# A change to a kernel

A Trainium2 kernel in Tile. Each change is traced through the code before it is run; then its result is given, and at the end why.

## The inputs

From the reference program:

~~~python
D_MODEL = 1024
BATCH = 1
SEQ = 1024
DEPTH = 2
CHUNK = 64
EPS = 1e-6
N_A = DEPTH // 2
N_B = DEPTH - N_A
A_CHUNK = 128
A_DFF = 2 * D_MODEL
A_GROUPS = 8
A_GROUP_DIM = A_DFF // A_GROUPS
B_HEADS = 16
B_HEAD_DIM = D_MODEL // B_HEADS
N_LEFT_CHUNKS = 8
BAND = (N_LEFT_CHUNKS + 1) * CHUNK
MAX_REL = 256
ATTN_SCALE = B_HEAD_DIM ** -0.5
NEG_INF = -1e30
FFN_HIDDEN = -(-8 * D_MODEL // (3 * 256)) * 256
kernel_name = "yoco_gmlp_chunked_relbias_attention_trunk"
_drawn_inputs = setup_inputs
def setup_inputs(seed: int = 0) -> dict:
    key = jax.random.key(seed)
    ks = jax.random.split(key, 18)
    return {
        "x": _normal(ks[0], (BATCH, SEQ, D_MODEL), 1.0),
        "a_norm": 1.0 + _normal(ks[1], (N_A, D_MODEL), 0.02),
        "a_w_in": _normal(ks[2], (N_A, D_MODEL, 2 * A_DFF), D_MODEL ** -0.5),
        "a_sgu_norm": 1.0 + _normal(ks[3], (N_A, A_DFF), 0.02),
        "a_w_spatial": _normal(ks[4], (N_A, A_GROUPS, A_CHUNK, A_CHUNK), A_CHUNK ** -0.5),
        "a_b_spatial": 1.0 + _normal(ks[5], (N_A, A_GROUPS, A_CHUNK), 0.1),
        "a_w_out": _normal(ks[6], (N_A, A_DFF, D_MODEL), A_DFF ** -0.5),
        "kv_norm": 1.0 + _normal(ks[7], (D_MODEL,), 0.02),
        "w_kv": _normal(ks[8], (D_MODEL, 2 * D_MODEL), D_MODEL ** -0.5),
        "b_norm": 1.0 + _normal(ks[9], (N_B, D_MODEL), 0.02),
        "b_w_q": _normal(ks[10], (N_B, D_MODEL, D_MODEL), D_MODEL ** -0.5),
        "b_rel_bias": _normal(ks[11], (N_B, B_HEADS, 2 * MAX_REL + 1), 0.1),
        "b_w_o": _normal(ks[12], (N_B, D_MODEL, D_MODEL), D_MODEL ** -0.5),
        "ffn_norm": 1.0 + _normal(ks[13], (DEPTH, D_MODEL), 0.02),
        "ffn_w_gate_up": _normal(ks[14], (DEPTH, D_MODEL, 2 * FFN_HIDDEN), D_MODEL ** -0.5),
        "ffn_w_down": _normal(ks[15], (DEPTH, FFN_HIDDEN, D_MODEL), FFN_HIDDEN ** -0.5),
        "final_norm": 1.0 + _normal(ks[16], (D_MODEL,), 0.02),
    }
def setup_inputs(seed=0):
    import zlib
    import numpy as np
    out = dict(_drawn_inputs(seed))
    spreads = {}
    factors = {'a_norm': 2.826,
     'a_sgu_norm': 6.062,
     'kv_norm': 8.0,
     'b_norm': 8.0,
     'b_rel_bias': 8.0,
     'ffn_norm': 3.338,
     'final_norm': 2.857}
    for name, (base, spread) in spreads.items():
        noise = np.random.default_rng([zlib.crc32(name.encode()), seed]).standard_normal(out[name].shape)
        drawn = base * np.exp(spread * noise) if base else spread * noise
        out[name] = __import__('jax').numpy.asarray(drawn.astype(out[name].dtype))
    for name, factor in factors.items():
        out[name] = (out[name] * factor).astype(out[name].dtype)
    return out
~~~

## The kernel

This version passes the check below. Parts that the changes do not touch are left out, as marked.

~~~python
from contextlib import ExitStack
import numpy as np
import concourse.bass as bass
import concourse.tile as tile
from concourse import mybir
from concourse.masks import make_identity
F32 = mybir.dt.float32
F32R = mybir.dt.float32r
I32 = mybir.dt.int32
AF = mybir.ActivationFunctionType
ALU = mybir.AluOpType
P = 128
D = 1024
S = 1024
KT = D // P
NTB = S // P
DFF_A = 2048
GA = 8
FF = 2816
FT = FF // P
NH = 16
HD = 64
NPAIR = NH // 2
WIN = 640
EPS = 1e-6
BIG = 3.0e38
MASK = 1.0e30
PBUFS = 4
FILL = 0.95
LAG = 2
HALF = (slice(0, 512), slice(512, 1024))
G_A, G_F0, G_F1, G_KV, G_B, G_FIN, G_SGU = 0, 8, 16, 24, 32, 40, 48
def _bc_mid(ap, n):
    return ap.rearrange("p (o c) -> p o c", o=1).broadcast_to([ap.shape[0], n, ap.shape[1]])
def _bc_last(ap, n):
    return ap.rearrange("p (c o) -> p c o", o=1).broadcast_to([ap.shape[0], ap.shape[1], n])
class Trunk:
    def __init__(self, tc, a, ctx):
        self.tc, self.nc, self.a, self.ctx = tc, tc.nc, a, ctx
        nc = self.nc
        cp = self.const = ctx.enter_context(tc.tile_pool(name="const", bufs=1))
        self.gv = cp.tile([P, 64], F32, name="gv")
        nc.sync.dma_start(self.gv, a["gv"])
        self.ident = cp.tile([P, P], F32, name="ident")
        make_identity(nc, self.ident)
        self.ones = cp.tile([P, P], F32, name="ones")
        nc.vector.memset(self.ones, 1.0)
        warm = cp.tile([P, 1], F32, name="warm")
        nc.scalar.activation(warm, self.ones[:, 0:1], AF.Gelu)
        self.rstdv = cp.tile([P, NTB], F32, name="rstdv")
        self.ss = cp.tile([P, NTB, 4], F32, name="ss")
        self.sst = cp.tile([P, NTB], F32, name="sst")
        for name in ("ms", "nt", "fr"):
            for _ in range(2):
                cp.tile([P, NTB], F32, name=name, bufs=2)
        cp.tile([P, NTB], F32, name="rstd")
        cp.tile([P, S], F32, name="rbc")
        cp.tile([P, 32], F32, name="pad")
        self.hp = ctx.enter_context(tc.tile_pool(name="h", bufs=1))
        self.wp = ctx.enter_context(tc.tile_pool(name="w", bufs=1))
# ... lines 61 to 63 left out
        self.NW = 4
    def pool(self, stack, name, bufs, psum=False, dram=False):
        kw = {}
        if psum:
            kw["space"] = bass.MemoryType.PSUM
        if dram:
            kw["space"] = bass.MemoryType.DRAM
        else:
            kw["reuse_waits"] = "tile"
        return stack.enter_context(self.tc.tile_pool(name=name, bufs=bufs, **kw))
    def prep_w(self, parts=1):
        nc = self.nc
        if self.wnext >= len(self.wlist):
            return
        src, gain = self.wlist[self.wnext]
        self.wnext += 1
        raw = self.wp.tile([P, 1024], F32, name="wraw", bufs=2)
        w = 1024 // parts
        for i in range(parts):
            nc.sync.dma_start(raw[:, i * w:(i + 1) * w], src[:, i * w:(i + 1) * w])
        if gain is not None:
            r3 = raw.rearrange("p (k c) -> p k c", k=KT)
            nc.gpsimd.tensor_tensor(r3, r3, _bc_last(self.gv[:, gain:gain + KT], P), ALU.mult)
        hi = self.wp.tile([P, 1024], F32R, name="whi", bufs=self.NW)
        lo = self.wp.tile([P, 1024], F32R, name="wlo", bufs=self.NW)
        for i in range(parts):
            c = slice(i * w, (i + 1) * w)
            self.split(hi[:, c], lo[:, c], raw[:, c])
        self.wq.append((hi, lo))
    def take_w(self):
        return self.wq.pop(0)
    def split(self, hi, lo, src):
        self.nc.scalar.copy(hi, src)
        self.nc.vector.tensor_tensor(lo, src, hi.bitcast(F32), ALU.subtract)
    def h_tiles(self, k):
        hi = self.hp.tile([P, S], F32R, name=f"hhi{k}")
        lo = self.hp.tile([P, S], F32R, name=f"hlo{k}")
        return hi, lo
    def scaled_split(self, x_t, k, gain):
        nc = self.nc
        hi, lo = self.h_tiles(k)
        if gain is None:
            self.split(hi, lo, x_t)
        else:
            g = self.gv[:, gain + k:gain + k + 1]
            nc.scalar.activation(hi, x_t, AF.Copy, scale=g)
            nc.vector.scalar_tensor_tensor(lo, x_t, g, hi.bitcast(F32), ALU.mult, ALU.subtract)
        return hi, lo
    def square_add(self, pool, acc, src, first, eng=None):
        nc = self.nc
        eng = eng or nc.gpsimd
        for o in range(0, src.shape[1], 512):
            w = min(512, src.shape[1] - o)
            c = slice(o, o + w)
            if first:
                nc.scalar.activation(acc[:, c], src[:, c], AF.Square)
            else:
                sq = pool.tile([P, w], F32, name="sq", bufs=2)
                nc.scalar.activation(sq, src[:, c], AF.Square)
                eng.tensor_tensor(acc[:, c], acc[:, c], sq, ALU.add)
    def square_back(self, pool, acc, src, first):
        nc = self.nc
        for c in HALF:
            sq = acc[:, c] if first else pool.tile([P, 512], F32, name="sq", bufs=2)
            nc.sync.dma_start(sq, src[:, c])
            nc.scalar.activation(sq, sq, AF.Square)
            if not first:
                nc.vector.tensor_tensor(acc[:, c], acc[:, c], sq, ALU.add)
    def rsqrt(self, pool, out, total, n):
        nc = self.nc
        w = out.shape[1]
        ms = self.const.tile([P, w], F32, name="ms", bufs=2)
        nc.vector.tensor_scalar(ms, total, 1.0 / n, EPS, ALU.mult, ALU.add)
        nc.vector.tensor_scalar(out.bitcast(I32), ms.bitcast(I32), -0.5, float(0x5F3759DF), ALU.mult, ALU.add)
        t = self.const.tile([P, w], F32, name="nt", bufs=2)
        for _ in range(3):
            nc.vector.tensor_tensor(t, ms, out, ALU.mult)
            nc.vector.scalar_tensor_tensor(t, t, -0.5, out, ALU.mult, ALU.mult)
            nc.vector.scalar_tensor_tensor(out, t, 1.5, out, ALU.add, ALU.mult)
    def stats(self, pool, st, acc, rstd):
        nc = self.nc
        w = acc.shape[1] // P
        for n in range(w):
            nc.tensor.matmul(st[:, n:n + 1], acc[:, n * P:(n + 1) * P], self.ones[:, 0:1], start=True, stop=True)
        self.rsqrt(pool, rstd, st[:, 0:w], D)
    def broadcast(self, pool, bc, rstd, out, tag=None):
        nc = self.nc
        w = rstd.shape[1]
        tag, bufs = tag or ("dg", 1)
        dg = pool.tile([P, w * P], F32, name="dg", tag=tag, bufs=bufs)
        nc.vector.tensor_tensor(
            dg.rearrange("p (n t) -> p n t", n=w), _bc_mid(self.ident, w), _bc_last(rstd, P), ALU.mult
        )
        nc.tensor.matmul(bc[:, 0:w * P], self.ones, dg, start=True, stop=True)
        if out is not None:
            nc.scalar.copy(out, bc[:, 0:w * P])
    def norm_input(self, pool, acc, x, gain):
        h = []
        for d in range(KT):
            h.append(self.scaled_split(x[d], d, gain))
        for d in range(KT):
            self.square_add(pool, acc, x[d], d == 0, self.nc.vector)
        return h
    def mm_cols(self, ps, w, h, kts=None):
        nc = self.nc
        whi, wlo = w
# ... lines 170 to 179 left out
    def mm_rows(self, psum, name, ws, ys, x, d, t):
        nc = self.nc
        last = len(ws) - 1
        ps = psum.tile([P, 512], F32, name=name)
        o = ps[:, 0:t.stop - t.start]
        c = slice(d * P, (d + 1) * P)
        for j, ((whi, wlo), (yhi, ylo)) in enumerate(zip(ws, ys)):
            for i, (wt, yt) in enumerate(((whi, yhi), (whi, ylo), (wlo, yhi))):
                nc.tensor.matmul(o, wt[:, c], yt[:, t], start=(j == 0 and i == 0), stop=(j == last and i == 2))
        nc.vector.tensor_tensor(x[d][:, t], x[d][:, t], o, ALU.add)
    def rows_all(self, psum, name, ws, ys, x):
        for d in range(KT):
            for s in range(2):
                self.mm_rows(psum, name, ws, ys, x, d, HALF[s])
    def run(self, stop=None):
# ... lines 195 to 211 left out
        with ExitStack() as xs:
            self.ps8 = self.pool(xs, "ps8", 8, psum=True)
            xp = self.pool(xs, "x", 1)
            x = [xp.tile([P, S], F32, name=f"x{d}") for d in range(KT)]
# ... lines 216 to 221 left out
            acc = self.const.tile([P, S], F32, name="rbc")
            h = self.norm_input(xp, acc, x, None)
            xr = self.pool(self.ctx, "xdram", 1, dram=True).tile([KT, P, S], F32, name="xr")
# ... lines 225 to 232 left out
    def dump(self, x):
        for d in range(KT):
            self.nc.sync.dma_start(self.a["out"][d], x[d])
    def mixer_a(self, x, xp):
        nc, a = self.nc, self.a
        with ExitStack() as st:
            dp = self.pool(st, "vdram", 1, dram=True)
            vd = dp.tile([GA, P, NTB, 256], F32, name="vd")
            cp = self.pool(st, "acst", 1)
            bbc = cp.tile([P, GA * P], F32, name="bbc")
            rstd = self.const.tile([P, NTB], F32, name="rstd")
            rstdv, ss = self.rstdv, self.ss
            psum = self.ps8
            wsr = cp.tile([P, GA, 2, P], F32R, name="wsr")
            acc = self.const.tile([P, S], F32, name="rbc")
            def bank():
                return psum.tile([P, 512], F32, name="ps")
            with ExitStack() as sv:
                tp = self.pool(sv, "avt", 1)
                ws = tp.tile([P, GA * P], F32, name="ws")
                h = [self.h_tiles(k) for k in range(KT)]
                def load_x(d, s):
                    t = HALF[s]
                    xt = x[d][:, t]
                    nc.scalar.dma_start(xt, a["xT"][d][:, t])
                    g = self.gv[:, G_A + d:G_A + d + 1]
                    hi, lo = h[d][0][:, t], h[d][1][:, t]
                    nc.scalar.activation(hi, xt, AF.Copy, scale=g)
                    nc.vector.scalar_tensor_tensor(lo, xt, g, hi.bitcast(F32), ALU.mult, ALU.subtract)
                    self.square_add(xp, acc[:, t], xt, d == 0)
# ... lines 263 to 270 left out
                for fb in range(4):
                    for half in range(2):
# ... lines 273 to 289 left out
                        for tt in range(4):
                            n = half * 4 + tt
                            vt = tp.tile([P, 512], F32, name="vt", bufs=4)
                            nc.scalar.activation(vt, ps[tt], AF.Gelu, scale=rstd[:, n:n + 1])
                            vsq = tp.tile([P, 512], F32, name="vsq", bufs=2)
# ... lines 295 to 298 left out
                        if fb == 0 and half == 1:
                            rbc = self.const.tile([P, S], F32, name="rbc")
# ... lines 301 to 310 left out
            with ExitStack() as su:
# ... lines 312 to 314 left out
                def prep_v(c, hf):
                    g, co = c // 2, (c % 2) * P
                    vr = up.tile([P, 4, P], F32, name="vr", bufs=2)
                    nc.sync.dma_start(vr, vd[g, :, hf * 4:hf * 4 + 4, co:co + P])
                    nc.vector.tensor_tensor(vr, vr, _bc_last(rstdv[:, hf * 4:hf * 4 + 4], P), ALU.mult)
                    vhi = up.tile([P, 4, P], F32R, name="vhi", bufs=2)
                    vlo = up.tile([P, 4, P], F32R, name="vlo", bufs=2)
                    self.split(vhi, vlo, vr)
                    vt[c, hf] = (vhi, vlo)
                def mix(c, n):
                    g, hf, m = c // 2, n // 4, n % 4
                    if n % 4 == 0:
                        pm["t"] = up.tile([P, 512], F32, name="mt", tag="t2", bufs=3)
# ... lines 328 to 344 left out
                    if hf == 0:
                        yt[c] = (yp.tile([P, S], F32R, name="yhi", bufs=3), yp.tile([P, S], F32R, name="ylo", bufs=3))
# ... lines 347 to 350 left out
                def do_u(c):
# ... lines 352 to 358 left out
                    u = up.tile([P, S], F32, name="u", bufs=2)
                    for s in range(2):
                        t = up.tile([P, 512], F32, name="ua", tag="t2", bufs=3)
# ... lines 362 to 383 left out
    def rows_late(self, psum, ws, ys, x, tok=HALF, done=None):
        nc = self.nc
        units = [(d, t) for t in tok for d in range(KT)] if done else [(d, t) for d in range(KT) for t in tok]
        for b in range(0, len(units), 8):
            us = units[b:b + 8]
            ps = [psum.tile([P, 512], F32, name="ps") for _ in us]
# ... lines 390 to 400 left out
    def ffn_slots(self, st, layer):
        hx = self.pool(st, f"hx{layer}", 1)
        hx.tile([P, 512], F32, name="pad")
        if layer == 0:
            tags = [(self.hp, f"hhi{i}") for i in range(8)] + [(self.hp, f"hlo{i}") for i in range(8)]
            tags += [(hx, f"hx_{i}") for i in range(12)]
        else:
            tags = [(hx, f"hx_{i}") for i in range(20)] + [(self.hp, f"hlo{i}") for i in range(8)]
        self.hx = hx
        self.slots = tags
    def slot(self, j, name, dtype=F32R):
        pool, tag = self.slots[j]
        return pool.tile([P, S], dtype, name=name, tag=tag)
    def scratch(self, name, dtype=F32):
        return self.hx.tile([P, S], dtype, name=name, tag="scr", bufs=3)
    def quad_load(self, layer, f):
        nc = self.nc
        raw = []
        for name in ("wg", "wup"):
            r = self.wp.tile([P, 1024], F32, name="wraw", bufs=2)
            nc.sync.dma_start(r, self.a[f"{name}{layer}"][f])
            raw.append(r)
        return {"raw": raw}
    def quad_places(self, q, keys):
        for k in keys:
            q[k] = (self.wp.tile([P, 1024], F32R, name="whi", bufs=self.NW),
                    self.wp.tile([P, 1024], F32R, name="wlo", bufs=self.NW))
    def quad_split(self, q, place, keys, src):
        hi, lo = q[place]
        w = src.shape[1]
        self.split(hi[:, 0:w], lo[:, 0:w], src)
        for i, k in enumerate(keys):
            q[k] = (hi[:, i * 512:(i + 1) * 512], lo[:, i * 512:(i + 1) * 512])
    def quad_sum12(self, q, s12):
        nc = self.nc
        g, u = q["raw"]
        q["s12"] = s12
        nc.gpsimd.tensor_tensor(s12[:, HALF[0]], u[:, HALF[0]], u[:, HALF[1]], ALU.add)
        nc.gpsimd.tensor_tensor(s12[:, HALF[1]], s12[:, HALF[0]], g[:, HALF[0]], ALU.subtract)
    def quad_sum34(self, q, s34):
        nc = self.nc
        g, u = q["raw"]
        q["s34"] = s34
        nc.gpsimd.tensor_tensor(s34[:, HALF[0]], g[:, HALF[0]], u[:, HALF[0]], ALU.subtract)
        nc.gpsimd.tensor_tensor(s34[:, HALF[1]], g[:, HALF[1]], q["s12"][:, HALF[1]], ALU.subtract)
    def quad_s12(self, q):
        if "s12" not in q:
            self.quad_sum12(q, self.scratch("s12"))
        self.quad_split(q, "S12", ("S1", "S2"), q["s12"])
    def quad_s34(self, q):
        if "s34" not in q:
            self.quad_sum34(q, self.scratch("s34"))
        self.quad_split(q, "S34", ("S3", "S4"), q["s34"])
    def quad_a(self, q):
        self.quad_split(q, "A", ("A11", "A12"), q["raw"][0])
    def quad_a22(self, q):
        self.quad_split(q, "AA", ("A22",), q["raw"][1][:, HALF[1]])
    QUAD = ("S12", "S34", "A", "AA")
    def down_load(self, layer, k):
        nc = self.nc
        src = self.a[f"wds{layer}"][k]
        r1 = self.wp.tile([P, 1024], F32, name="wraw", bufs=2)
        nc.sync.dma_start(r1, src)
        r2 = self.scratch(f"r2_{k}")
        nc.sync.dma_start(r2[:, 512:768], src[:, 768:1024])
        a11, a12, a21, a22 = (r1[:, c:c + 256] for c in (0, 256, 512, 768))
        TT = nc.gpsimd.tensor_tensor
        TT(r2[:, 0:256], a11, a21, ALU.subtract)
        TT(a21, a21, r2[:, 512:768], ALU.add)
        TT(a22, a21, a11, ALU.subtract)
        TT(r2[:, 256:512], a12, a22, ALU.subtract)
        return {"r1": r1, "r2": r2, "g": k // 4, "j": k % 4}
    def down_t1(self, q):
        hi = self.wp.tile([P, 1024], F32R, name="whi", bufs=self.NW)
        lo = self.wp.tile([P, 1024], F32R, name="wlo", bufs=self.NW)
        self.split(hi, lo, q.pop("r1"))
        for i, k in enumerate(("A11", "A12", "S1", "S2")):
            q[k] = (hi[:, i * 256:(i + 1) * 256], lo[:, i * 256:(i + 1) * 256])
    def down_t2(self, q):
        hi = self.wp.tile([P, 1024], F32R, name="whi", bufs=self.NW)
        lo = self.wp.tile([P, 1024], F32R, name="wlo", bufs=self.NW)
        self.split(hi[:, 0:768], lo[:, 0:768], q.pop("r2")[:, 0:768])
        for i, k in enumerate(("S3", "S4", "A22")):
            q[k] = (hi[:, i * 256:(i + 1) * 256], lo[:, i * 256:(i + 1) * 256])
    def b_plain(self, B, i, xe, xo, ge, go):
        nc = self.nc
        for (x_t, g, r, j) in ((xe, ge, 1, 0), (xo, go, 2, 8)):
            hi, lo = self.slot(j + i, f"b{r}h_{i}"), self.slot(j + 4 + i, f"b{r}l_{i}")
            nc.scalar.activation(hi, x_t, AF.Copy, scale=g)
            nc.vector.scalar_tensor_tensor(lo, x_t, g, hi.bitcast(F32), ALU.mult, ALU.subtract)
            for c in range(2):
                B[f"B{r}{c + 1}", i] = (hi[:, HALF[c]], lo[:, HALF[c]])
    def b_sums(self, B, i, xe, xo, ge, go):
        nc = self.nc
        t1, t2 = HALF
        e, t = self.scratch(f"e{i}"), self.scratch(f"t{i}")
        th, tl, t4 = (self.slot(j + i, f"b{k}_{i}") for k, j in (("th", 16), ("tl", 20), ("t4", 24)))
        stt = nc.vector.scalar_tensor_tensor
        nc.scalar.activation(e, xe, AF.Copy, scale=ge)
        nc.vector.tensor_tensor(t[:, t1], e[:, t2], e[:, t1], ALU.subtract)
        stt(t[:, t2], xo[:, t2], go, t[:, t1], ALU.mult, ALU.subtract)
        stt(e[:, t1], xo[:, t1], go, t[:, t2], ALU.mult, ALU.subtract)
        self.split(th, tl, t)
        self.split(t4[:, t1], t4[:, t2], e[:, t1])
        B["T1", i], B["T2", i] = ((th[:, c], tl[:, c]) for c in HALF)
        B["T4", i] = (t4[:, t1], t4[:, t2])
    def b_sum3(self, B, i, xe, xo, ge, go):
        nc = self.nc
        e = self.scratch(f"f{i}")[:, HALF[0]]
        nc.scalar.activation(e, xe[:, HALF[1]], AF.Copy, scale=ge)
        hi, lo = B["T3", i] = B["B12", i]
        nc.vector.scalar_tensor_tensor(e, xo[:, HALF[1]], go, e, ALU.mult, ALU.subtract)
        self.split(hi, lo, e)
    def product(self, ps, A, B, pairs, start, stop, goes_on=False):
        nc = self.nc
        (ahi, alo), key = A, B[0]
        for i in pairs:
            c = slice(i * P, (i + 1) * P)
            bhi, blo = B[1][key, i]
            for n, (w, h) in enumerate(((ahi, bhi), (ahi, blo), (alo, bhi))):
                nc.tensor.matmul(ps, w[:, c], h, start=(start and i == pairs[0] and n == 0),
                                 stop=(stop and i == pairs[-1] and n == 2), skip_group_check=goes_on)
    def ffn(self, x, layer, sqp):
        nc, a = self.nc, self.a
        with ExitStack() as st:
            psum = self.ps8 if layer == 0 else self.pool(st, "psF", 8, psum=True)
            dp = self.pool(st, f"fdram{layer}", 1, dram=True)
            xd = dp.tile([KT, P, S], F32, name="xd")
            yd = dp.tile([FT, P, S], F32, name="yd")
            td = dp.tile([(FT - 6) // 2, 7, P, S], F32, name="td")
            self.ffn_slots(st, layer)
            acc = self.const.tile([P, S], F32, name="rbc")
            rstd = self.const.tile([P, NTB], F32, name="rstd")
            gain = (G_F0, G_F1)[layer]
            xt = list(x)
            def xplace(d, name, dtype=F32):
                if layer == 0:
                    return sqp.tile([P, S], dtype, name=name, tag=f"x{d}")
                return self.hp.tile([P, S], dtype, name=name, tag=f"hhi{d}")
            def bank():
                return psum.tile([P, 512], F32, name="ps")
            gains = [self.gv[:, gain + d:gain + d + 1] for d in range(KT)]
            q0 = self.quad_load(layer, 0)
            self.quad_places(q0, ("G", "U"))
            self.quad_split(q0, "G", ("A11", "A12"), q0["raw"][0])
            self.quad_split(q0, "U", ("A21", "A22"), q0["raw"][1])
            q = self.quad_load(layer, 1)
            self.quad_sum12(q, self.slot(22, "s12_1", F32))
            self.quad_sum34(q, self.slot(23, "s34_1", F32))
            B = {}
            for i in range(4):
                for d in (2 * i, 2 * i + 1):
                    nc.sync.dma_start(xd[d], x[d])
                self.b_plain(B, i, x[2 * i], x[2 * i + 1], gains[2 * i], gains[2 * i + 1])
            add, mul, sub = ALU.add, ALU.mult, ALU.subtract
            TT = nc.vector.tensor_tensor
            t1, t2 = HALF
            def outs(f):
                places = (0, 1, 4 if f == 1 else 6, (3, 5, 7)[f % 3])
                return [xplace(j, f"{n}{f}") for j, n in zip(places, ("ac", "bu", "gg", "yy"))]
            ys = {}
            def y_parts(f):
                p = (f - 2) // 2
                ye, yo = ys.pop(f), ys.pop(f + 1)
                t = self.scratch(f"ty{f}")
                def out(n, y, place):
                    hi = xplace(place, f"yh{f}_{n}", F32R)
                    nc.scalar.copy(hi, y)
                    lo = y.bitcast(F32R)
                    TT(lo, y, hi.bitcast(F32), sub)
                    nc.sync.dma_start(td[p, 2 * n], hi.bitcast(F32))
                    nc.sync.dma_start(td[p, 2 * n + 1], y)
                def t12():
                    TT(t[:, t1], ye[:, t2], ye[:, t1], sub)
                    TT(t[:, t2], yo[:, t2], t[:, t1], sub)
                yield t12
                def t34():
                    TT(ye[:, t2], yo[:, t2], ye[:, t2], sub)
                    t4 = xplace(4, f"yt{f}", F32R)
                    r = t4[:, t2].bitcast(F32)
                    TT(r, yo[:, t1], t[:, t2], sub)
                    nc.scalar.copy(t4[:, t1], r)
                    TT(t4[:, t2], r, t4[:, t1].bitcast(F32), sub)
                    nc.sync.dma_start(td[p, 6], t4.bitcast(F32))
                yield t34
                yield lambda: out(1, yo, 2)
                yield lambda: out(0, ye, 4)
                yield lambda: out(2, t, 2)
            def gate(o, s, src):
                TT(o[2][:, HALF[s]], src, rbc[:, HALF[s]], mul)
                nc.scalar.activation(o[2][:, HALF[s]], o[2][:, HALF[s]], AF.Silu)
            def up(o, s, other, eng=None):
                y = o[3][:, HALF[s]]
                TT(y, y, rbc[:, HALF[s]], mul)
                TT(y, y, o[2][:, HALF[s]], mul)
            c11, c12, c21, c22 = (bank() for _ in range(4))
            self.quad_places(q, self.QUAD)
            def plain(m, banks):
                for i in range(4):
                    for r in "12":
                        for n, ps in enumerate(banks):
                            self.product(ps, q0[f"A{m}{r}"], (f"B{r}{n + 1}", B), [i],
                                         r == "1" and i == 0, r == "2" and i == 3)
            plain(1, (c11, c12))
            for i in range(4):
                self.b_sums(B, i, x[2 * i], x[2 * i + 1], gains[2 * i], gains[2 * i + 1])
                if i == 1:
                    self.quad_s12(q)
                    self.quad_s34(q)
            self.quad_a(q)
            o0 = [None, None, xplace(2, "gg0"), xplace(3, "yy0")]
            for s, ps in enumerate((c11, c12)):
                nc.scalar.copy(o0[2][:, HALF[s]], ps)
            plain(2, (c21, c22))
            for s, ps in enumerate((c21, c22)):
                nc.scalar.copy(o0[3][:, HALF[s]], ps)
            for i in range(4):
                self.b_sum3(B, i, x[2 * i], x[2 * i + 1], gains[2 * i], gains[2 * i + 1])
            self.quad_a22(q)
            def prod(ps, A, b, start=False, stop=True):
                self.product(ps, q[A], (b, B), range(4), start, stop, True)
            qn = self.quad_load(layer, 2)
            self.quad_places(qn, self.QUAD)
            pa, pd = bank(), bank()
            prod(pa, "A11", "B11", True)
            o = outs(1)
            ac, bu, gg, yy = o
            nc.scalar.copy(ac[:, t1], pa)
            prod(pd, "S4", "B22", True)
            prod(pa, "A12", "B21")
            nc.scalar.copy(gg[:, t1], pa)
            self.quad_s12(qn)
            pb, pc = bank(), bank()
            prod(pb, "S2", "T2", True)
            TT(bu[:, t1], pb, ac[:, t1], add)
            TT(gg[:, t2], pd, bu[:, t1], add)
            prod(pc, "S1", "T1", True)
            nc.scalar.copy(ac[:, t2], pc)
            TT(gg[:, t2], gg[:, t2], ac[:, t2], add)
            prod(pb, "S3", "T3")
            self.quad_a(qn)
            TT(bu[:, t2], pb, ac[:, t1], add)
            TT(yy[:, t2], bu[:, t2], ac[:, t2], add)
            self.quad_s34(qn)
            prod(pb, "A22", "T4")
            TT(yy[:, t1], pb, ac[:, t1], add)
            late = [o0, o]
            for d in range(KT):
                self.square_back(sqp or self.hx, acc, xd[d], d == 0)
            self.quad_a22(qn)
            q = qn
            wl = [(a[f"wd{layer}"][f], None) for f in (0, 1, FT - 4, FT - 3, FT - 2, FT - 1)]
            todo = []
            def some(n=1):
                for _ in range(n):
                    if todo:
                        todo.pop(0)()
            for f in range(2, FT):
                more = f + 1 < FT
                if more:
                    qn = self.quad_load(layer, f + 1)
                    self.quad_places(qn, self.QUAD)
                else:
                    self.wlist, self.wnext = wl + (self.att_w if layer == 0 else []), 0
                o = outs(f)
                ac, bu, gg, yy = o
                pa, pb, pc = bank(), bank(), bank()
                prod(pa, "A11", "B11", True)
                nc.scalar.copy(ac[:, t1], pa)
                prod(pb, "S2", "T2", True)
                TT(bu[:, t1], pb, ac[:, t1], add)
                some(2 + (f + 1) % 2)
                prod(pc, "S1", "T1", True)
                nc.scalar.copy(ac[:, t2], pc)
                self.quad_s12(qn) if more else self.prep_w()
                prod(pa, "A12", "B21")
                if f > 2:
                    gate(o, 0, pa)
                self.quad_a(qn) if more else self.prep_w()
                prod(pb, "S3", "T3")
                TT(bu[:, t2], pb, ac[:, t1], add)
                if f == 2:
                    bc = [bank(), bank()]
                    self.stats(None, bc[0], acc, rstd)
                    rbc = self.const.tile([P, S], F32, name="rbc")
                prod(pc, "S4", "B22", stop=True)
                if f == 2:
                    for s in range(2):
                        self.broadcast(self.hx, bc[s], rstd[:, 4 * s:4 * s + 4], rbc[:, HALF[s]], ("scr", 3))
                    for k in range(2):
                        _, _, g, y = late[k]
                        TT(g, g, rbc, mul)
                        nc.scalar.activation(g, g, AF.Silu)
                        TT(y, y, rbc, mul)
                        TT(y, y, g, mul)
                        nc.sync.dma_start(yd[k], y)
                    gate(o, 0, pa)
                TT(yy[:, t2], bu[:, t2], ac[:, t2], add)
                TT(gg[:, t2], pc, bu[:, t1], add)
                gate(o, 1, gg[:, t2])
                up(o, 1, None)
                if more:
                    self.quad_s34(qn)
                else:
                    d0 = self.down_load(layer, 0)
                    self.down_t1(d0)
                prod(pb, "A22", "T4", stop=True)
                TT(yy[:, t1], pb, ac[:, t1], add)
                up(o, 0, None)
                self.quad_a22(qn) if more else self.down_t2(d0)
                if f < FT - 4:
                    ys[f] = yy
                    if f % 2:
                        todo += y_parts(f - 1)
                else:
                    nc.sync.dma_start(yd[f], yy)
                q = qn
            yt = {}
            def load_y(f, j):
                r = self.slot(j, f"y{f}", F32)
                nc.sync.dma_start(r, yd[f])
                yt[f] = (self.slot(j + 1, f"y{f}h"), self.slot(j + 2, f"y{f}l"))
                self.split(*yt[f], r)
            load_y(0, 16)
            load_y(1, 19)
            x = [None] * KT
            order = (2, 4, 5, 7, 6, 0, 1, 3)
            for d in order:
# ... lines 729 to 731 left out
            T = {}
# ... lines 733 to 750 left out
            for d in order:
                for s in range(2):
                    self.mm_rows(psum, "ps", ws2, y2, x, d, HALF[s])
            def dprod(q, bank_, A, key, into, start=False, stop=False):
                ahi, alo = q[A]
                for i in range(2):
                    c = slice(i * P, (i + 1) * P)
                    bhi, blo = T[q["g"], key, i]
                    for n, (w, h) in enumerate(((ahi, bhi), (ahi, blo), (alo, bhi))):
                        nc.tensor.matmul(q[bank_], w[:, c], h, start=(start and i == 0 and n == 0),
                                         stop=(stop and i == 1 and n == 2), skip_group_check=True)
                for d, s in into:
                    o = x[q["j"] + 4 * d][:, HALF[s]]
                    TT(o, o, q[bank_], add)
# ... lines 765 to 833 left out
            def finish(t):
                w = t.stop - t.start
                nb = w // P
                fr = self.const.tile([P, nb], F32, name="fr", bufs=2)
# ... lines 838 to 865 left out
    def attention(self, h, acc, xr):
        nc, a = self.nc, self.a
        with ExitStack() as st:
            dp = self.pool(st, "odram", 1, dram=True)
            od = dp.tile([NPAIR, P, S], F32, name="od")
# ... lines 871 to 876 left out
            rstd = self.const.tile([P, NTB], F32, name="rstd")
            state = {}
            pp.tile([P, 32], F32, name="pad")
            def norm():
                t = ps_t.tile([P, 1024], F32, name="pt")
                self.stats(pp, t, acc, rstd)
                t = ps_t.tile([P, 1024], F32, name="pt")
                state["rbc"] = self.const.tile([P, S], F32, name="rbc")
                for s in range(2):
                    self.broadcast(pp, t[:, HALF[s]], rstd[:, 4 * s:4 * s + 4], state["rbc"][:, HALF[s]],
                                   ("p", PBUFS))
            def proj_steps(p):
                cur = {}
                for kind in "vkq":
                    for kt in range(KT):
                        def step(kind=kind, kt=kt):
                            if kt == 0:
                                if p == 0 and kind == "k":
                                    t = ps_s.tile([P, 2, 512], F32, name="s")
                                    cur["ps"] = [t[:, 0, :], t[:, 1, :]]
                                else:
                                    cur["ps"] = [ps_pj.tile([P, 512], F32, name="pj") for _ in range(2)]
# ... lines 899 to 910 left out
            def finish(p, kind, ps):
                f = kq.tile([P, S], F32, name="pf", bufs=1)
# ... lines 913 to 919 left out
                if kind == "q":
                    for j in range(2):
                        r, o = slice(64 * j, 64 * j + 64), slice(64 - 64 * j, 128 - 64 * j)
                        q = kq.tile([P, S], F32R, name="qd", bufs=3)
                        qlo = kq.tile([P, S], F32R, name="qlo", bufs=3)
# ... lines 925 to 930 left out
                elif kind == "k":
                    for j in range(2):
                        r, o = slice(64 * j, 64 * j + 64), slice(64 - 64 * j, 128 - 64 * j)
                        k = kq.tile([P, S], F32R, name="kd", bufs=3)
# ... lines 935 to 937 left out
                else:
                    vt = kq.tile([P, NTB, 2, P], F32R, name="vt", bufs=2)
                    tp = ps_t.tile([P, 1024], F32, name="pt")
# ... lines 941 to 948 left out
            def load_bias(hd):
                nb = pp.tile([P, WIN], F32, name="nb", bufs=2)
                nc.sync.dma_start(nb, a["bias"][hd])
                nc.scalar.mul(nb, nb, -1.0)
                state["b", hd] = nb
            def scores(p, j, b):
# ... lines 955 to 959 left out
                ps = ps_s.tile([P, 2, 512], F32, name="s")
# ... lines 961 to 968 left out
                pt = pp.tile([P, WIN], F32, name="p", bufs=PBUFS)
                mn = pp.tile([P, 1], F32, name="mn", bufs=4)
# ... lines 971 to 975 left out
                sm = pp.tile([P, 1], F32, name="sm", bufs=4)
                nc.scalar.activation(pt[:, 0:nc_], pt[:, 0:nc_], AF.Exp, bias=mn, scale=-1.0, accum_out=sm)
                rc = pp.tile([P, 1], F32, name="rc", bufs=4)
# ... lines 979 to 981 left out
            def transposes(p, j, b):
                nk = min(b + 1, 5)
                pt = state.pop(("p", p, j, b))
                tp = ps_t.tile([P, 1024], F32, name="pt")
                for i in range(nk):
                    nc.tensor.transpose(tp[:, i * P:(i + 1) * P], pt[:, i * P:(i + 1) * P], self.ident)
                if b % 2 == 0:
                    state["t", p, j, b // 2] = (
                        pp.tile([P, 2 * WIN], F32R, name="thi", bufs=2), pp.tile([P, 2 * WIN], F32R, name="tlo", bufs=2))
                thi, tlo = state["t", p, j, b // 2]
                o = (b % 2) * WIN
                self.split(thi[:, o:o + nk * P], tlo[:, o:o + nk * P], tp[:, 0:nk * P])
            def values(p, j, u):
# ... lines 995 to 998 left out
                po = ps_o.tile([P, 256], F32, name="po")
# ... lines 1000 to 1013 left out
                lo = pp.tile([64, 256], F32, name="olo", bufs=2)
# ... lines 1015 to 1017 left out
            def att_steps(p):
# ... lines 1019 to 1021 left out
                def start():
                    state[p, "o"] = kq.tile([P, S], F32, name="o", bufs=1)
                    load_bias(2 * p)
                    load_bias(2 * p + 1)
# ... lines 1026 to 1034 left out
                def end():
                    nc.sync.dma_start(od[p], state.pop((p, "o")))
# ... lines 1037 to 1039 left out
            def reload():
                for d in range(KT):
                    x.append(self.hp.tile([P, S], F32, name=f"xb{d}", tag=f"hhi{d}"))
                    nc.sync.dma_start(x[d], xr[d])
            def out_steps(t):
                cur = {}
                def load():
                    cur["ys"] = []
                    for q in range(2):
                        o = kq.tile([P, S], F32, name="pf", bufs=1)
                        nc.sync.dma_start(o, od[t + q])
                        i = (2 * (t + q)) % 8
                        yhi = self.hp.tile([P, S], F32R, name=f"o{t + q}h", tag=f"hlo{i}")
                        ylo = self.hp.tile([P, S], F32R, name=f"o{t + q}l", tag=f"hlo{i + 1}")
                        self.split(yhi, ylo, o)
                        cur["ys"].append((yhi, ylo))
                    cur["ws"] = [self.take_w(), self.take_w()]
# ... lines 1057 to 1062 left out
                def end():
                    self.prep_w()
                    self.prep_w()
# ... lines 1066 to 1089 left out
    def cols(w):
        m = w.shape[1] // P
        return np.ascontiguousarray(w.reshape(KT, P, m, P).transpose(2, 1, 0, 3)).reshape(m, P, KT * P)
    def cols2(w):
        w = cols(w)
        k = w.reshape(w.shape[0], P, KT // 2, 2, P).transpose(0, 1, 3, 2, 4)
        return np.ascontiguousarray(k).reshape(w.shape)
    def rows(w):
        return np.ascontiguousarray(w).reshape(w.shape[0] // P, P, D)
# ... lines 1099 to 1129 left out
_OUT = (KT, P, S)
def kernel(**inputs):
    import concourse.bacc as _bacc
    from concourse.bass_utils import run_bass_kernel_spmd as _run
    nc = _bacc.Bacc("TRN2", target_bir_lowering=False, num_devices=1)
    arrays = prepare(inputs)
    a = {k: nc.dram_tensor(k, v.shape, mybir.dt.from_np(v.dtype), kind="ExternalInput").ap() for k, v in arrays.items()}
    a["out"] = nc.dram_tensor("out", _OUT, F32, kind="ExternalOutput").ap()
    with tile.TileContext(nc) as tc, ExitStack() as ctx:
        Trunk(tc, a, ctx).run()
    r = _run(nc, [arrays], core_ids=[0])
    got = r.results[0]["out"].reshape(D, S)
    return np.ascontiguousarray(got.T).reshape(1, S, D)
~~~

## The check

Each version is built for the chip and then run in the instruction-level simulator with its race detector on. The run must end, and the outputs must be finite and agree with the reference within bounds. A version can fail by a data race, a semaphore race, a deadlock, NaN or inf, wrong values, a read of memory that it has not written, or a refusal by the build. The simulator fills memory that was never written with NaN and refuses most reads of bytes that still belong to an earlier tile. Tile gives a tile its slot at its first write; tiles of one tag take their slots in the order in which the code first writes them, while other ready work may be reordered; a deadlock over slots is found when the kernel is built.

## Change 1, to the kernel above

~~~diff
--- before.py
+++ after.py
@@ -61,7 +61,7 @@
         self.wlist = []
         self.wnext = 0
         self.wq = []
-        self.NW = 4
+        self.wi = 0
     def pool(self, stack, name, bufs, psum=False, dram=False):
         kw = {}
         if psum:
@@ -84,12 +84,18 @@
         if gain is not None:
             r3 = raw.rearrange("p (k c) -> p k c", k=KT)
             nc.gpsimd.tensor_tensor(r3, r3, _bc_last(self.gv[:, gain:gain + KT], P), ALU.mult)
-        hi = self.wp.tile([P, 1024], F32R, name="whi", bufs=self.NW)
-        lo = self.wp.tile([P, 1024], F32R, name="wlo", bufs=self.NW)
+        hi, lo = self.w_next()
         for i in range(parts):
             c = slice(i * w, (i + 1) * w)
             self.split(hi[:, c], lo[:, c], raw[:, c])
         self.wq.append((hi, lo))
+    def w_place(self, i):
+        i %= 4
+        return (self.wp.tile([P, 1024], F32R, name="whi", tag=f"whi{i}"),
+                self.wp.tile([P, 1024], F32R, name="wlo", tag=f"wlo{i}"))
+    def w_next(self):
+        self.wi += 1
+        return self.w_place(self.wi - 1)
     def take_w(self):
         return self.wq.pop(0)
     def split(self, hi, lo, src):
@@ -421,10 +427,12 @@
             nc.sync.dma_start(r, self.a[f"{name}{layer}"][f])
             raw.append(r)
         return {"raw": raw}
-    def quad_places(self, q, keys):
-        for k in keys:
-            q[k] = (self.wp.tile([P, 1024], F32R, name="whi", bufs=self.NW),
-                    self.wp.tile([P, 1024], F32R, name="wlo", bufs=self.NW))
+    PLACES = {"S12": 2, "S34": 0, "A": 3}
+    def quad_places(self, q, f):
+        for k, i in self.PLACES.items():
+            q[k] = self.w_place(self.wi + i - 2)
+        c = HALF[f % 2]
+        q["AA"] = tuple(t[:, c] for t in self.aa)
     def quad_split(self, q, place, keys, src):
         hi, lo = q[place]
         w = src.shape[1]
@@ -455,7 +463,6 @@
         self.quad_split(q, "A", ("A11", "A12"), q["raw"][0])
     def quad_a22(self, q):
         self.quad_split(q, "AA", ("A22",), q["raw"][1][:, HALF[1]])
-    QUAD = ("S12", "S34", "A", "AA")
     def down_load(self, layer, k):
         nc = self.nc
         src = self.a[f"wds{layer}"][k]
@@ -471,14 +478,12 @@
         TT(r2[:, 256:512], a12, a22, ALU.subtract)
         return {"r1": r1, "r2": r2, "g": k // 4, "j": k % 4}
     def down_t1(self, q):
-        hi = self.wp.tile([P, 1024], F32R, name="whi", bufs=self.NW)
-        lo = self.wp.tile([P, 1024], F32R, name="wlo", bufs=self.NW)
+        hi, lo = self.w_next()
         self.split(hi, lo, q.pop("r1"))
         for i, k in enumerate(("A11", "A12", "S1", "S2")):
             q[k] = (hi[:, i * 256:(i + 1) * 256], lo[:, i * 256:(i + 1) * 256])
     def down_t2(self, q):
-        hi = self.wp.tile([P, 1024], F32R, name="whi", bufs=self.NW)
-        lo = self.wp.tile([P, 1024], F32R, name="wlo", bufs=self.NW)
+        hi, lo = self.w_next()
         self.split(hi[:, 0:768], lo[:, 0:768], q.pop("r2")[:, 0:768])
         for i, k in enumerate(("S3", "S4", "A22")):
             q[k] = (hi[:, i * 256:(i + 1) * 256], lo[:, i * 256:(i + 1) * 256])
@@ -541,7 +546,7 @@
                 return psum.tile([P, 512], F32, name="ps")
             gains = [self.gv[:, gain + d:gain + d + 1] for d in range(KT)]
             q0 = self.quad_load(layer, 0)
-            self.quad_places(q0, ("G", "U"))
+            q0["G"], q0["U"] = self.w_next(), self.w_next()
             self.quad_split(q0, "G", ("A11", "A12"), q0["raw"][0])
             self.quad_split(q0, "U", ("A21", "A22"), q0["raw"][1])
             q = self.quad_load(layer, 1)
@@ -594,7 +599,6 @@
                 TT(y, y, rbc[:, HALF[s]], mul)
                 TT(y, y, o[2][:, HALF[s]], mul)
             c11, c12, c21, c22 = (bank() for _ in range(4))
-            self.quad_places(q, self.QUAD)
             def plain(m, banks):
                 for i in range(4):
                     for r in "12":
@@ -605,9 +609,11 @@
             for i in range(4):
                 self.b_sums(B, i, x[2 * i], x[2 * i + 1], gains[2 * i], gains[2 * i + 1])
                 if i == 1:
+                    for k, j in self.PLACES.items():
+                        q[k] = self.w_place(self.wi + j - 2)
                     self.quad_s12(q)
-                    self.quad_s34(q)
-            self.quad_a(q)
+                    self.quad_a(q)
+            self.quad_s34(q)
             o0 = [None, None, xplace(2, "gg0"), xplace(3, "yy0")]
             for s, ps in enumerate((c11, c12)):
                 nc.scalar.copy(o0[2][:, HALF[s]], ps)
@@ -616,38 +622,54 @@
                 nc.scalar.copy(o0[3][:, HALF[s]], ps)
             for i in range(4):
                 self.b_sum3(B, i, x[2 * i], x[2 * i + 1], gains[2 * i], gains[2 * i + 1])
+            self.aa = self.w_place(self.wi + 1 - 2)
+            q["AA"] = tuple(t[:, t2] for t in self.aa)
             self.quad_a22(q)
-            def prod(ps, A, b, start=False, stop=True):
+            def prod(q, ps, A, b, start=False, stop=False):
                 self.product(ps, q[A], (b, B), range(4), start, stop, True)
+            def last(f, q, o, ps):
+                gg, yy = o[2:]
+                prod(q, ps, "A22", "T4", stop=True)
+                y = yy[:, t1]
+                if f == 1:
+                    nc.scalar.copy(y, ps)
+                    return
+                TT(y, ps, rbc[:, t1], mul)
+                TT(y, y, gg[:, t1], mul)
+                if f < FT - 4:
+                    ys[f] = yy
+                    if f % 2:
+                        todo.extend(y_parts(f - 1))
+                else:
+                    nc.sync.dma_start(yd[f], yy)
             qn = self.quad_load(layer, 2)
-            self.quad_places(qn, self.QUAD)
-            pa, pd = bank(), bank()
-            prod(pa, "A11", "B11", True)
+            self.quad_places(qn, 2)
+            pb, pd = bank(), bank()
+            prod(q, pb, "A11", "B11", True)
             o = outs(1)
             ac, bu, gg, yy = o
-            nc.scalar.copy(ac[:, t1], pa)
-            prod(pd, "S4", "B22", True)
-            prod(pa, "A12", "B21")
-            nc.scalar.copy(gg[:, t1], pa)
+            nc.scalar.copy(ac[:, t1], pb)
+            prod(q, pd, "S4", "B22", True, True)
+            pa = bank()
+            prod(q, pa, "A12", "B21", True, True)
+            TT(gg[:, t1], pa, ac[:, t1], add)
             self.quad_s12(qn)
-            pb, pc = bank(), bank()
-            prod(pb, "S2", "T2", True)
-            TT(bu[:, t1], pb, ac[:, t1], add)
+            prod(q, pb, "S2", "T2")
+            nc.scalar.copy(bu[:, t1], pb)
             TT(gg[:, t2], pd, bu[:, t1], add)
-            prod(pc, "S1", "T1", True)
+            pc = bank()
+            prod(q, pc, "S1", "T1", True, True)
             nc.scalar.copy(ac[:, t2], pc)
             TT(gg[:, t2], gg[:, t2], ac[:, t2], add)
-            prod(pb, "S3", "T3")
             self.quad_a(qn)
-            TT(bu[:, t2], pb, ac[:, t1], add)
-            TT(yy[:, t2], bu[:, t2], ac[:, t2], add)
+            prod(q, pb, "S3", "T3")
+            TT(yy[:, t2], pb, ac[:, t2], add)
             self.quad_s34(qn)
-            prod(pb, "A22", "T4")
-            TT(yy[:, t1], pb, ac[:, t1], add)
             late = [o0, o]
             for d in range(KT):
                 self.square_back(sqp or self.hx, acc, xd[d], d == 0)
             self.quad_a22(qn)
+            before = (1, q, o, pb)
             q = qn
             wl = [(a[f"wd{layer}"][f], None) for f in (0, 1, FT - 4, FT - 3, FT - 2, FT - 1)]
             todo = []
@@ -655,65 +677,82 @@
                 for _ in range(n):
                     if todo:
                         todo.pop(0)()
+            def normed(k):
+                _, _, g, y = late[k]
+                TT(g, g, rbc, mul)
+                nc.scalar.activation(g, g, AF.Silu)
+                TT(y, y, rbc, mul)
+                TT(y, y, g, mul)
+                nc.sync.dma_start(yd[k], y)
             for f in range(2, FT):
                 more = f + 1 < FT
                 if more:
                     qn = self.quad_load(layer, f + 1)
-                    self.quad_places(qn, self.QUAD)
+                    self.quad_places(qn, f + 1)
                 else:
                     self.wlist, self.wnext = wl + (self.att_w if layer == 0 else []), 0
                 o = outs(f)
                 ac, bu, gg, yy = o
                 pa, pb, pc = bank(), bank(), bank()
-                prod(pa, "A11", "B11", True)
-                nc.scalar.copy(ac[:, t1], pa)
-                prod(pb, "S2", "T2", True)
-                TT(bu[:, t1], pb, ac[:, t1], add)
+                prod(q, pb, "A11", "B11", True)
+                nc.scalar.copy(ac[:, t1], pb)
+                prod(q, pc, "S1", "T1", True)
+                nc.scalar.copy(ac[:, t2], pc)
+                last(*before)
+                if f == 3:
+                    normed(1)
                 some(2 + (f + 1) % 2)
-                prod(pc, "S1", "T1", True)
-                nc.scalar.copy(ac[:, t2], pc)
+                prod(q, pb, "S2", "T2")
+                nc.scalar.copy(bu[:, t1], pb)
                 self.quad_s12(qn) if more else self.prep_w()
-                prod(pa, "A12", "B21")
-                if f > 2:
-                    gate(o, 0, pa)
-                self.quad_a(qn) if more else self.prep_w()
-                prod(pb, "S3", "T3")
-                TT(bu[:, t2], pb, ac[:, t1], add)
+                def p2():
+                    prod(q, pa, "A12", "B21", True, True)
+                    TT(gg[:, t1], pa, ac[:, t1], add)
+                def p3():
+                    prod(q, pc, "S4", "B22", stop=True)
+                    TT(gg[:, t2], pc, bu[:, t1], add)
+                def p7():
+                    prod(q, pb, "S3", "T3")
+                    TT(yy[:, t2], pb, ac[:, t2], add)
                 if f == 2:
+                    p3()
+                    self.quad_a22(qn)
+                    p2()
                     bc = [bank(), bank()]
                     self.stats(None, bc[0], acc, rstd)
                     rbc = self.const.tile([P, S], F32, name="rbc")
-                prod(pc, "S4", "B22", stop=True)
-                if f == 2:
+                    self.quad_a(qn)
+                    p7()
                     for s in range(2):
                         self.broadcast(self.hx, bc[s], rstd[:, 4 * s:4 * s + 4], rbc[:, HALF[s]], ("scr", 3))
-                    for k in range(2):
-                        _, _, g, y = late[k]
-                        TT(g, g, rbc, mul)
-                        nc.scalar.activation(g, g, AF.Silu)
-                        TT(y, y, rbc, mul)
-                        TT(y, y, g, mul)
-                        nc.sync.dma_start(yd[k], y)
-                    gate(o, 0, pa)
-                TT(yy[:, t2], bu[:, t2], ac[:, t2], add)
-                TT(gg[:, t2], pc, bu[:, t1], add)
-                gate(o, 1, gg[:, t2])
-                up(o, 1, None)
-                if more:
+                    gate(o, 1, gg[:, t2])
+                    gate(o, 0, gg[:, t1])
+                    up(o, 1, None)
+                    normed(0)
+                    self.quad_s34(qn)
+                elif more:
+                    p3()
+                    gate(o, 1, gg[:, t2])
+                    self.quad_a22(qn)
+                    p2()
+                    gate(o, 0, gg[:, t1])
+                    self.quad_a(qn)
+                    p7()
+                    up(o, 1, None)
                     self.quad_s34(qn)
                 else:
+                    p2()
+                    gate(o, 0, gg[:, t1])
+                    self.prep_w()
+                    p7()
                     d0 = self.down_load(layer, 0)
                     self.down_t1(d0)
-                prod(pb, "A22", "T4", stop=True)
-                TT(yy[:, t1], pb, ac[:, t1], add)
-                up(o, 0, None)
-                self.quad_a22(qn) if more else self.down_t2(d0)
-                if f < FT - 4:
-                    ys[f] = yy
-                    if f % 2:
-                        todo += y_parts(f - 1)
-                else:
-                    nc.sync.dma_start(yd[f], yy)
+                    up(o, 1, None)
+                    p3()
+                    gate(o, 1, gg[:, t2])
+                    last(f, q, o, pb)
+                    self.down_t2(d0)
+                before = (f, q, o, pb)
                 q = qn
             yt = {}
             def load_y(f, j):
~~~

### Trace

1. Hunks in order.
   - `__init__`: `self.NW = 4` becomes `self.wi = 0`.
   - `prep_w`: hi/lo come from `w_next()`. New `w_place` uses tags `whi0..3` and `wlo0..3`, one slot each (pool `bufs=1`).
   - `quad_places`: fixed places S12=2, S34=0, A=3 relative to `wi - 2`. AA becomes a half of `self.aa`, chosen by `f % 2`. `QUAD` is dropped.
   - `down_t1`, `down_t2`, and q0's G and U use `w_next`.
   - Prologue: S12 and A are split inside the `b_sums` loop, S34 after it. `self.aa` sits on place 1.
   - `prod` takes `q`, with `stop` defaulting to False. New `last` does the A22·T4 product one iteration late. P1 now accumulates in `pb`.
   - f = 1 block: products re-banked; `late` rows finished by `normed(k)`.
   - Loop: closures `p2`, `p3`, `p7`; three branches (f == 2, middle, f == 21).

2. Space. Before, four `whi` and four `wlo` slots of 4 KiB; now four tags of each with one slot. The total is equal, so there is no growth.

3. Algebra. Old: C11 = P1+P2, U2 = P1+P6, C22 = P1+P6+P7+P5, C21 = P1+P6+P7+P4, C12 = U2+P5+P3.
   - New `pb` goes through P1, P1+P6 (copied to `bu` t1), +P7, +P4.
   - `gg` t1 = `pa` (P2) + `ac` t1 (P1). `yy` t2 = `pb` + `ac` t2 (P5). `yy` t1 = `pb`. `gg` t2 = `pc` (P5+P3) + `bu` t1.
   - The sums match the old ones. At f = 1, `pd` plus `bu` t1 plus `ac` t2 gives C12 as well.

4. Does an open accumulation (`stop=False`) read by ScalarE matter? The Trainium skill's PSUM page says `last_mm` has no observable effect and that a synchronised read of a partial sum mid-group is allowed. Each bank holds one group, begun by `start=True` over its 512 columns, so no second `first_mm` clears its bits. `skip_group_check` stays True. Closed.

5. Weight places. Call `wi - 2` after G and U base 0: G is 0, U is 1.
   - f = 1: S12 takes 2, A takes 3, S34 takes 0 after `plain(1)` has read G, `self.aa` takes 1 after `plain(2)` has read U.
   - f = 2 weights: `quad_s12(qn)` is written before the S2 and S1 products of f = 1. Its slot waits for those products, which do not need it; no cycle.
   - Middle trip, f = 10: S1 and S2 products precede `quad_s12(qn)`, `p2` (A12) precedes `quad_a(qn)`, and `p3` (S4) and `p7` (S3) precede `quad_s34(qn)`.
   - Last trip, f = 21: the first `prep_w` takes place 2, the second place 3 after `p2`. `down_t1` takes place 0, whose S34 still has a reader in the later `p3`; `p3` does not depend on `down_t1`, so nothing closes a circle. `down_t2` takes place 1 after `last`.

6. AA halves. f = 1 is in HALF[1], f = 2 in HALF[0]. In iteration f, `quad_a22(qn)` overwrites the half of f−1, whose only product is in `last(*before)`, earlier in the same iteration. Accesses are within one tracked tile, so the overwrite is ordered behind the read.

7. PSUM slots. Up to f = 1, eight first writes: c11, c12, c21, c22, pb, pd, pa, pc. At f = 2, pb and pc can use the released c11 and c12 while f = 1's `pb` stays until `last`. With five tiles at f = 2 and three per trip after, plus one carried `pb`, eight slots suffice.

8. Activation tiles.
   - `gg` for f ≥ 2 is on place 6; gg(f−1) t1 is last read in `last`, before gg(f) is first written.
   - `yy` of f = 1 is on place 5 and is finished by `normed(1)` at f = 3; place 5 is next taken at f = 4. `yy0` on place 3 is finished by `normed(0)` at f = 2 and retaken at f = 3.
   - `todo` gets `y_parts(2)` in iteration 4 before `some(3)`, matching the old timing, and ends with `y_parts(16)` in iteration 18.
   - `rbc` is absent at `last(1)`, but `if f == 1` returns before it is read.

9. Is `gg` t2 written before each `up(o, 1, None)`? `up` runs `TT(y, y, o[2][:, HALF[s]], mul)`, so it reads `gg[:, t2]`, which only `p3` (then `gate(o, 1, ...)`) writes.
   - f = 2: `p3` comes first, `gate(o, 1, gg[:, t2])` before `up`. Good.
   - Middle: `p3()`, `gate(o, 1, ...)`, `quad_a22`, `p2`, gate 0, `quad_a`, `p7`, `up(o, 1, None)`. Good.
   - f = 21: `p2()`, `gate(o, 0, ...)`, `prep_w`, `p7()`, `down_load`, `down_t1`, `up(o, 1, None)`, and only then `p3()` and `gate(o, 1, gg[:, t2])`.

   In that last branch `gg` is a fresh tile from `outs(21)` on place 6. Its only writes so far are columns 0 to 511, by `p2` and gate 0. Columns 512 to 1023 have no write under this tile; the bytes are those left by f = 20's `gg`.

10. Could scheduling rescue it? Dependencies follow trace order: `up`'s read precedes `p3`'s write, so `p3`'s TT becomes a write after that read and is held behind it. On every schedule `up` reads the earlier tile's bytes. Layer 0 meets this first; layer 1 repeats it.

11. Remaining places. `raw` slots: `quad_load(f + 1)` waits for readers all placed in iteration f−1. Scratch at f = 2 goes s12, dg, dg, s34 with three slots, and the first dg is released by its matmul. Left-out lines of `finish`, `out_steps` and `mixer_a` cannot be checked for other uses of the weight tags.

12. Weighing. The weight-place rotation and the late product close. The certain fault is the f = 21 branch, where `up(o, 1, None)` reads `gg[:, t2]` before `p3()` writes it. Those bytes still belong to f = 20's tile, which the simulator refuses; were they tolerated, row 21 of `yd` would be wrong. The forecast is a refused read in layer 0's last loop trip.

Verdict before the run: it reads memory that it has not written, or goes out of bounds (chance of passing: 3 in 100).

### Result

The version read memory that it had not written, or went out of bounds.

~~~text
RuntimeError: Attempt to read data for sbuf tensor gg21_7516 (id: 884) accessed memory that's potentially conflicting with
  - gg20_7396 (line 543, 
~~~

## Trying a fix

Step 9 found this fault. The message's gg21_7516 is the tile of outs(21) on place 6, whose columns 512 to 1023 up(o, 1, None) reads before p3() writes them; gg20_7396 is the previous trip's tile, still owning those bytes. The message is cut after its line 543.

~~~diff
--- before.py
+++ after.py
@@ -746,9 +746,9 @@
                     self.prep_w()
                     p7()
+                    p3()
+                    gate(o, 1, gg[:, t2])
                     d0 = self.down_load(layer, 0)
                     self.down_t1(d0)
                     up(o, 1, None)
-                    p3()
-                    gate(o, 1, gg[:, t2])
                     last(f, q, o, pb)
                     self.down_t2(d0)
~~~

With p3 and the second gate first, both halves of gg21 are written before their reads, in both layers. S4 is also read before down_t1 takes place 0, so the move adds no slot dependence. No tile or byte is added, and pc holds S1 until p3 adds S4. What remains is a fault after the loop in left-out lines that use the fixed weight places, or wrong values; the first-in, first-out use of the four places makes that unlikely. Chance of passing: 85 in 100.

The patched version passed the check.

The run confirms the cause of step 9: with the half written first, the read is accepted and the outputs agree, though the patched version was not run on a chip. The patch cures the fault. It also places `p3()` ahead of `down_load` and `down_t1`, giving up the late place that the change chose. `down_t1` already had to wait for S4's reader, since both use place 0.

## Why change 1 failed

The rule comes from the check: most reads of bytes that still belong to an earlier tile are refused, and this one was. A tile's first half, once written, does not cover its second. Before the change the fused loop body ran `gate(o, 1, gg[:, t2])` ahead of `up(o, 1, None)` on every trip, the last included. The change wrote three branches, and two of them kept that order.

A chip would be harmed, by the code: row 21's second half would be multiplied by stale bytes, most likely row 20's gate, and go to `yd[f]` wrong.

The trace in hindsight. Steps 9 and 10 decided it: step 9 listed the f = 21 branch call by call and named the earlier owner of place 6, and step 10 showed that no schedule rescues the read.

The pass of the patched version bears out, for the build and the simulator, the rest of the change: the weight-place rotation of step 5, including `quad_s12(qn)` written ahead of the S2 and S1 products, the `self.aa` halves, the PSUM slots, the activation tiles and the scratch order. Step 5's point on `down_t1` traced ahead of `p3` rests on the failing version, which got through the build, where a deadlock over slots is found; the patched version no longer has that order. The left-out users of the weight tags, which step 11 could not check, raised no fault. The runs showed no second fault.

To carry over. When a change reorders helper calls separately in several branches of a loop, list for each branch which half of each fresh tile is written before each helper reads it. The last-trip branch, with its own order, needs its own list.
